# A change to a kernel

A Trainium2 kernel in raw Bass. Each change is traced through the code before it is run; then its result is given, and at the end why.

## The inputs

From the reference program:

~~~python
D_MODEL = 1024
BATCH = 1
SEQ = 1024
DEPTH = 2
SSD_HEADS = 8
SSD_HEAD_DIM = 64
SSD_GROUPS = 2
SSD_STATE = 128
SSD_CONV = 5
SSD_CHUNK = 128
SSD_INNER = SSD_HEADS * SSD_HEAD_DIM
SSD_XBC = SSD_INNER + 2 * SSD_GROUPS * SSD_STATE
GMLP_GROUPS = 4
GMLP_GROUP_DIM = 64
GMLP_WIDTH = GMLP_GROUPS * GMLP_GROUP_DIM
GMLP_CHUNK = 128
ATTN_HEADS = 4
ATTN_HEAD_DIM = 64
ATTN_WIDTH = ATTN_HEADS * ATTN_HEAD_DIM
ATTN_WINDOWS = (128, 512, 2048)
ATTN_DILATIONS = (1, 4, 16)
REL_BUCKETS = 32
REL_MAX_DISTANCE = 1024
MIX_WIDTH = SSD_INNER + GMLP_WIDTH + ATTN_WIDTH
IN_WIDTHS = (SSD_XBC, SSD_INNER, 2 * SSD_HEADS, GMLP_WIDTH, GMLP_WIDTH, ATTN_WIDTH, ATTN_WIDTH, ATTN_WIDTH)
IN_WIDTH = SSD_XBC + SSD_INNER + 2 * SSD_HEADS + 2 * GMLP_WIDTH + 3 * ATTN_WIDTH
FFN_DIM = 2816
FFN_CONV = 3
NORM_EPS = 1e-6
NEG_INF = -1e30
kernel_name = 'hybrid_ssd_gmlp_dilated_attn_encoder'
_drawn_inputs = setup_inputs
def setup_inputs(seed: int = 0) -> dict:
    key = jax.random.key(seed)
    ks = jax.random.split(key, 24)
    nrm = lambda k, shape, scale: jax.random.normal(k, shape, jnp.float32) * scale
    dt0 = jnp.exp(jax.random.uniform(ks[5], (DEPTH, 2, SSD_HEADS), jnp.float32,
                                     math.log(1e-3), math.log(1e-1)))
    return {
        'x': nrm(ks[0], (BATCH, SEQ, D_MODEL), 1.0),
        'mix_norm_gain': 1.0 + nrm(ks[1], (DEPTH, D_MODEL), 0.02),
        'w_in': nrm(ks[2], (DEPTH, D_MODEL, IN_WIDTH), D_MODEL ** -0.5),
        'ssd_conv_w': nrm(ks[3], (DEPTH, SSD_CONV, SSD_XBC), SSD_CONV ** -0.5),
        'ssd_conv_b': nrm(ks[4], (DEPTH, SSD_XBC), 0.02),
        'ssd_dt_bias': dt0 + jnp.log(-jnp.expm1(-dt0)),
        'ssd_a_log': jnp.log(jax.random.uniform(ks[6], (DEPTH, 2, SSD_HEADS), jnp.float32, 1.0, 16.0)),
        'ssd_d': 1.0 + nrm(ks[7], (DEPTH, SSD_HEADS), 0.02),
        'ssd_out_gain': 1.0 + nrm(ks[8], (DEPTH, SSD_INNER), 0.02),
        'gmlp_v_gain': 1.0 + nrm(ks[9], (DEPTH, GMLP_WIDTH), 0.02),
        'gmlp_w_s': nrm(ks[10], (DEPTH, GMLP_GROUPS, GMLP_CHUNK, GMLP_CHUNK), GMLP_CHUNK ** -0.5),
        'gmlp_b_s': 1.0 + nrm(ks[11], (DEPTH, GMLP_GROUPS, GMLP_CHUNK), 0.02),
        'attn_q_gain': 1.0 + nrm(ks[12], (DEPTH, ATTN_HEAD_DIM), 0.02),
        'attn_k_gain': 1.0 + nrm(ks[13], (DEPTH, ATTN_HEAD_DIM), 0.02),
        'rel_bias_table': nrm(ks[14], (REL_BUCKETS, ATTN_HEADS), 0.2),
        'w_out': nrm(ks[15], (DEPTH, MIX_WIDTH, D_MODEL), MIX_WIDTH ** -0.5),
        'ffn_norm_gain': 1.0 + nrm(ks[16], (DEPTH, D_MODEL), 0.02),
        'ffn_w_up': nrm(ks[17], (DEPTH, D_MODEL, 2 * FFN_DIM), D_MODEL ** -0.5),
        'ffn_conv_w': nrm(ks[18], (DEPTH, FFN_CONV, 2 * FFN_DIM), FFN_CONV ** -0.5),
        'ffn_conv_b': nrm(ks[19], (DEPTH, 2 * FFN_DIM), 0.02),
        'ffn_w_down': nrm(ks[20], (DEPTH, FFN_DIM, D_MODEL), FFN_DIM ** -0.5),
    }
def setup_inputs(seed=0):
    import zlib
    import numpy as np
    out = dict(_drawn_inputs(seed))
    spreads = {}
    factors = {'ssd_d': 7.777,
     'ssd_out_gain': 3.649,
     'gmlp_v_gain': 7.428,
     'gmlp_b_s': 7.479,
     'attn_q_gain': 8.0,
     'attn_k_gain': 8.0,
     'rel_bias_table': 4.821,
     'ffn_norm_gain': 3.344,
     'ffn_conv_b': 3.377}
    for name, (base, spread) in spreads.items():
        noise = np.random.default_rng([zlib.crc32(name.encode()), seed]).standard_normal(out[name].shape)
        drawn = base * np.exp(spread * noise) if base else spread * noise
        out[name] = __import__('jax').numpy.asarray(drawn.astype(out[name].dtype))
    for name, factor in factors.items():
        out[name] = (out[name] * factor).astype(out[name].dtype)
    return out
~~~

## The kernel

This version passes the check below. Parts that the changes do not touch are left out, as marked.

~~~python
import concourse.bass as bass
from concourse import mybir
from contextlib import ExitStack
import numpy as np
F32 = mybir.dt.float32
F32R = mybir.dt.float32r
ALU = mybir.AluOpType
ACT = mybir.ActivationFunctionType
AX = mybir.AxisListType
P = 128
DEPTH, SEQ, DM = 2, 1024, 1024
KT = DM // P
NT = SEQ // P
# ... lines 14 to 63 left out
W_ORDER = [(dt, th) for part in range(2) for th in range(2) for dt in range(part * 4, part * 4 + 4)]
# ... lines 65 to 104 left out
def trunk(nc, xT, xtok, wst, params, consts, onehot, lnrow, table, outT):
# ... lines 106 to 114 left out
    with ExitStack() as ctx:
        top = [-(-nc.sbuf_base // 32) * 32]
        def place(name, shape, at=None, dt=F32):
            size = 4 * int(np.prod(shape[1:]))
            if at is None:
                at = top[0]
                top[0] += -(-size // 32) * 32
            return nc.alloc_sbuf_tensor_at(name, shape, dt, offset=at)
# ... lines 123 to 126 left out
        CST = place("CST", [P, 4 * P + 20])
# ... lines 128 to 153 left out
        NACS = place("NACS", [P, NT, 16])
        QGN = place("QGN", [P, 1])
        ident, tri_f, tri_b, ones = (CST[:, i * P:(i + 1) * P] for i in range(4))
# ... lines 157 to 163 left out
        HL = place("HL", [P, KT, SEQ], h_at + KT * SEQ * 4, F32R)
        x_at = top[0]
        top[0] += KT * SEQ * 4
        X = place("X", [P, KT, SEQ], x_at)
        XL = place("XL", [P, KT, SEQ], x_at, F32R)
        KX = place("KX", [P, AH_, SEQ], x_at, F32R)
        QH = place("QH", [P, AH_, SEQ], x_at + 4 * AH_ * SEQ, F32R)
        YT = place("YT", [P, NT, INNER + GW], x_at)
        YA = place("YA", [P, 2, SEQ], x_at + 4 * NT * (INNER + GW))
        u_at = top[0]
        assert u_at + 57376 <= nc.sbuf_top, (u_at + 57376, nc.sbuf_top)
        ACC = place("ACC", [P, SEQ], u_at)
        SQ = place("SQ", [P, 4, HALF], u_at + 4096)
        HF = place("HF", [P, 4, HALF], u_at + 12288)
        RB = place("RB", [P, HALF], u_at + 20480)
        SQV = place("SQV", [P, DM], u_at + 32768)
        ROW = place("ROW", [AH_, 2 * SEQ], u_at + 40992)
        OH = place("OH", [NBUCK, 2 * SEQ], u_at + 49184)
        XTOK = place("XTOK", [P, NT, DM], u_at)
        SQT = place("SQT", [P, 2, DM], u_at + 32768)
        KN = place("KN", [P, NT, AW], u_at)
        QN = place("QN", [P, NT, AW], u_at + 8192)
        VX = place("VX", [P, NT, AH_, 2 * AD], u_at + 16384, F32R)
        JUNK8 = place("JUNK8", [P, NT, AW], u_at + 32768)
        PAD = place("PAD", [P, 2, SEQ + 4], u_at + 32768)
        CV = place("CV", [P, 2, SEQ], u_at + 40992)
        KL = place("KL", [P, 2, SEQ], u_at + 49184, F32R)
        QL = place("QL", [P, 2, SEQ], u_at + 49184, F32R)
        TOE = place("TOE", [P, 2, SEQ], u_at)
        PTX = place("PTX", [P, 2, NT, P], u_at + 8192, F32R)
        LG = place("LG", [P, 2, SEQ], u_at + 32768)
        ST = place("ST", [P, 2, 4, UC], u_at + 40992)
# ... lines 196 to 201 stand in the diff
        CVG = place("CVG", [P, 2, SEQ], u_at)
        CVV = place("CVV", [P, 2, SEQ], u_at + 8192)
        RAWB = place("RAWB", [P, 2, 1024], u_at + 16384)
        TMP = place("TMP", [P, 3, HALF], u_at + 24576)
        QS = place("QS", [P, HALF], u_at + 30720)
        UU = place("UU", [P, HALF], u_at + 32768)
        T2H = place("T2H", [P, 4, HALF], u_at + 34816, F32R)
        T1H = place("T1H", [P, 4, HALF], u_at + 43008, F32R)
        AR = place("AR", [P, 8, 2, HALF], u_at + 24576, F32R)
        ARL = place("ARL", [P, 8, 2, HALF], u_at + 24576)[:, :, 1]
        m_at = [h_at]
        def work(name, shape):
            t = place(name, shape, m_at[0])
            m_at[0] += 4 * int(np.prod(shape[1:]))
            assert m_at[0] <= x_at
            return t
        BW = work("BW", [P, NT, INNER])
        CURF = work("CURF", [P, INNER])
        XS = work("XS", [P, 2, INNER])
        BC = work("BC", [P, 2, GROUPS, P])
        XW = work("XW", [P, INNER])
        seg_at = m_at[0]
        SEG = [work("SEG0", [P, 4, 4, P]), SEG1]
        XWA = place("XWA", [P, 2, INNER], seg_at)
        BSTA = place("BSTA", [P, 2, GROUPS * STATE], seg_at + 2 * 4 * INNER)
        Y1 = work("Y1", [P, INNER])
        Y2 = work("Y2", [P, INNER])
        Y3 = work("Y3", [P, INNER])
        MHL = place("MHL", [P, 2, 4, P], m_at[0], F32R)
        IDR = place("IDR", [P, P], m_at[0] + 4096, F32R)
        FAR = place("FAR", [P, 2, P], m_at[0] + 4608, F32R)
        SEL = place("SEL", [P, 16], m_at[0] + 5632, F32R)
# ... lines 234 to 236 left out
        PS = ctx.enter_context(nc.psum_tensor("PS", [P, 8, HALF], F32))
# ... lines 238 to 243 left out
        xsq_act, xsq_dve, dve_step = sem("xsq_act"), sem("xsq_dve"), sem("dve_step")
# ... lines 245 to 267 left out
        acst_full, rows_full, far_step = sem("acst_full"), sem("rows_full"), sem("far_step")
        t_full, bst_ready, xs_ready = sem("t_full"), sem("bst_ready"), sem("xs_ready")
        ab_full, curf_ready, y12_done, gt_done = sem("ab_full"), sem("curf_ready"), sem("y12_done"), sem("gt_done")
        far_ready, ldt_ready = sem("far_ready"), sem("ldt_ready")
        y3_ready, p_step = sem("y3_ready"), sem("p_step")
        exp_ready, w_masked, yo_full, sf_full = sem("exp_ready"), sem("w_masked"), sem("yo_full"), sem("sf_full")
# ... lines 274 to 285 left out
        att_done = sem("att_done")
# ... lines 287 to 299 left out
        def bank(b, n=1):
            return PS[:, b, :] if n == 1 else PS[:, b:b + n, :].rearrange("p a b -> p (a b)")
# ... lines 302 to 322 left out
        def per_head(t, w=HD):
            return t.unsqueeze(2).to_broadcast((P, t.shape[1], w))
# ... lines 325 to 327 left out
        def _(sp):
# ... lines 329 to 348 left out
            def toe(l, j):
                i, h = divmod(j, AH_)
# ... lines 351 to 373 left out
            def act_load(l, i):
                th, k = divmod(i, FT)
                sp.dma_start(ARL[:, RING[i % 8]], act_d[k][:, half(th)]).then_inc(ar_full[i // 2 % 4], 16)
            def feed(l):
# ... lines 378 to 402 left out
                for d in range(4, 2 * NG):
                    th, last = divmod(d - 4, NG)
# ... lines 405 to 414 left out
            for l in range(DEPTH):
                if l == 0:
# ... lines 417 to 420 left out
                    for h in range(AH_):
                        sp.dma_start(toe_rows[:, h, :], row_d[h:h + 1, :].to_broadcast((P, 2 * SEQ))
# ... lines 423 to 456 left out
                for part in range(2):
                    sp.wait_ge(yn_ready, l * NT + 6 + 2 * part)
                    sp.wait_ge(yt_full, 2 + l * NT + 6 + 2 * part)
                    k = slice(part * 4, part * 4 + 4)
                    sp.dma_start(X[:, k], (xspill if l else xT)[:, k]).then_inc(x_back[part], 16)
# ... lines 462 to 468 left out
        def _(pool):
            pool.sem_inc(w_ready, 2)
            step = Steps(pool, p_step)
            def split(u, s, skipped):
                for hf in range(2):
# ... lines 474 to 483 left out
                    nc.gpsimd.tensor_tensor(lo, raw, hi.bitcast(F32), ALU.subtract).then_inc(w_ready, 1)
# ... lines 485 to 488 left out
            def combined(l, s):
# ... lines 490 to 496 left out
                TT(s2, s1, a11, ALU.subtract).then_inc(sa_done, 1)
                TT(s3, a11, a21, ALU.subtract).then_inc(sa_done, 1)
                def low(i, t):
                    pool.wait_ge(sh_done, n * PR + i + 1)
                    return TT(ring(WL, s * PR + i), t, ring(WH, s * PR + i).bitcast(F32), ALU.subtract
                              ).then_inc(sw_ready, 1)
                low(0, a11)
                low(1, s2)
                low(2, s1)
                pool.wait_ge(sw_ready, n * PR + 3)
                TT(s1, a12, s2, ALU.subtract).then_inc(sa_done, 1)
                low(3, s3)
                low(4, a12)
                low(5, s1)
                low(6, a22)
# ... lines 512 to 550 left out
        def _(pe):
            def mm3(out, ws, xs, first, last, before=None, onto=False):
                (wh, wl), (xh, xl) = ws, xs
                ins = nc.tensor.matmul(out, wh, xh, start=first, stop=False, skip_group_check=onto)
                if before is not None:
                    ins.then_inc(before, 1)
                nc.tensor.matmul(out, wh, xl, start=False, stop=False, skip_group_check=onto)
                return nc.tensor.matmul(out, wl, xh, start=False, stop=last, skip_group_check=onto)
# ... lines 559 to 569 left out
            def norm_back(n, th):
                pe.wait_ge(rs_ready, 4 + 2 * (n - 1) + th + 1)
                for t in range(4):
                    last = nc.tensor.matmul(PS[:, norm_at(n, th), t * P:(t + 1) * P],
                                            IR[:, th, t:t + 1].to_broadcast((P, P)), ident, start=True, stop=True)
# ... lines 575 to 594 left out
            def second_unit(l, u, s):
                unit_ready(l, u)
                for f in range(4):
                    ct, th = divmod(f, 2)
# ... lines 599 to 653 left out
            def first_keys_unit():
                def turn(i):
                    th, k = divmod(i, KT)
# ... lines 657 to 661 left out
                    for t in range(4):
                        last = nc.tensor.transpose(PS[:, XT_BANK[i % 4], t * P:(t + 1) * P],
                                                   XTOK[:, th * 4 + t, k * P:(k + 1) * P], ident)
# ... lines 665 to 684 left out
            for s in (chunk_done, yss_ready, ra_done, yl_ready, yh_ready,
                      yt_full, act_ready, exp_ready, curf_ready, y12_done,
                      w_masked, ab_full, yd_full, yz_ready):
                pe.sem_inc(s, 1)
            for s in (exp_ready, yz_ready, yd_full, w_masked, yt_full, yl_ready):
                pe.sem_inc(s, 1)
            for l in range(DEPTH):
# ... lines 692 to 702 left out
                def heads_turn(f):
# ... lines 704 to 709 left out
                    for t in range(NT):
                        last = nc.tensor.transpose(
                            PS[:, 6 + t // 4, (t % 4) * P:(t % 4 + 1) * P],
                            (KN, QN)[f // 2][:, t, f % 2 * P:(f % 2 + 1) * P], ident)
# ... lines 714 to 722 left out
                def decays():
                    pe.wait_ge(dta_ready, l + 1)
                    for d, tri in enumerate((tri_f, tri_b)):
                        nc.tensor.matmul(PS[:, 5, d * 64:(d + 1) * 64], tri, DTA[:, :, d * 8:(d + 1) * 8],
                                         start=(d == 0), stop=True, skip_group_check=True)
                    nc.tensor.matmul(PS[:, 5, 128:256], ones, DTA[:], start=False, stop=True,
                                     skip_group_check=True).then_inc(acs_full, 1)
                def decays_turn():
                    pe.wait_ge(acs_ready, l + 1)
                    nc.tensor.transpose(PS[:, 4, 0:P], ACS[:].rearrange("p c e -> p (c e)"), ident).then_inc(acst_full, 1)
                between = {2: lambda: heads_turn(3), 6: decays, 8: decays_turn}
                for f in range(2 * XBC_T):
                    if f in between:
                        between[f]()
                    u, (ct, th) = QKV_U + f // 4, divmod(f % 4, 2)
# ... lines 738 to 742 left out
                def scores(j):
                    i, h = divmod(j, AH_)
# ... lines 745 to 753 left out
                def turn(j):
# ... lines 755 to 758 left out
                    for t in range(NT):
                        last = nc.tensor.transpose(PS[:, 4 + t // 4, (t % 4) * P:(t % 4 + 1) * P],
                                                   LG[:, j % 2, t * P:(t + 1) * P], ident)
                    last.then_inc(pt_full, 1)
                def values(j):
                    i, h = divmod(j, AH_)
# ... lines 765 to 772 left out
                def fold_head(j):
                    i, h = divmod(j, AH_)
                    if h == 0 and l * NT + i:
                        pe.wait_ge(att_done, l * NT + i)
# ... lines 777 to 782 left out
                def gates(first, end):
                    for x in range(first, end):
                        j, k = divmod(x, KT)
# ... lines 786 to 796 left out
                    gates(G_AT[j], G_AT[j + 1])
                    if j + 1 < STEPS:
                        scores(j + 1)
                    turn(j)
                    if j:
                        values(j - 1)
                    if j >= 2:
                        fold_head(j - 2)
                gates(G_AT[STEPS], STEPS * KT)
                pe.wait_ge(a_full, a0 + A_UP)
                pe.sem_inc(w_used, 1)
                def ra_turn(i):
                    par = (i + 1) % 2
                    for j in range(6):
                        last = nc.tensor.transpose(PS[:, 3 * par + j // 4, (j % 4) * P:(j % 4 + 1) * P],
                                                   back(i)[:, j, :], ident)
                    last.then_inc(ra_t_full, 1)
                def ra_state(i, first=False):
                    n, par = l * LINKS + i, (i + 1) % 2
                    pe.wait_ge(ra_bst, n + 1)
                    pe.wait_ge(ra_xw, n + 1)
                    if not first:
                        pe.wait_ge(ra_done, n)
                    for g in range(GROUPS):
                        last = nc.tensor.matmul(PS[:, 2 + 3 * par, g * 256:(g + 1) * 256],
                                                BSTA[:, par, g * P:(g + 1) * P],
                                                XWA[:, par, g * 256:(g + 1) * 256], start=True, stop=True)
                    last.then_inc(ra_s_full, 1)
                def rows_twice():
                    pe.wait_ge(ldt_ready, l + 1)
                    for part in range(2):
                        for low in range(2):
                            last = nc.tensor.matmul(PS[low * 64:low * 64 + 64, 6, part * P:(part + 1) * P],
                                                    ident[:, part * 64:part * 64 + 64], par_("w_dt"),
                                                    start=True, stop=True, skip_group_check=True)
# ... lines 832 to 837 stand in the diff
                fold_head(STEPS - 2)
                pe.wait_ge(a_free, 4 + a0 + A_UP)
                pe.wait_ge(lg_ready, sb + STEPS)
                tile_in(0)
                ra_turn(0)
                pe.wait_ge(ra_t_full, l * LINKS + 1)
                pe.sem_inc(xbs_used, 1)
                tile_in(1)
                ra_turn(1)
                fold_head(STEPS - 1)
                rows_twice()
                ra_state(0, first=True)
                pe.wait_ge(ra_t_full, l * LINKS + 2)
                pe.sem_inc(xbs_used, 1)
                for i in range(2, LINKS):
                    tile_in(i)
                    ra_turn(i)
# ... lines 855 to 860 stand in the diff
                    for g in range(GROUPS):
                        last = nc.tensor.matmul(PS[:, 1, (2 + g) * P:(3 + g) * P], XBS[:, par, 4 + g, :],
                                                XBS[:, par, 6 + g, :], start=True, stop=True)
                    last.then_inc(t_full, 1)
                def sums(n, j):
                        g, d = divmod(j, 2)
                        pe.wait_ge(exp_ready, n * 4 + j + 1)
                        nc.tensor.matmul(bank(2 + j % 2), IDR[:, :],
                                         FAR[:, d, :].unsqueeze(1).to_broadcast((P, 4, P)),
                                         start=True, stop=False, skip_group_check=True)
# ... lines 871 to 878 stand in the diff
                    if c:
                        pe.wait_ge(curf_ready, 1 + l * LINKS + c)
                        pe.wait_ge(y12_done, 1 + l * LINKS + c - 1)
                    if not end:
                        pe.wait_ge(y2_ready, l * LINKS + c)
                    for d in range(0 if c else 1, 1 if end else 2):
                        for g in range(GROUPS):
                            cols = slice(g * 256, (g + 1) * 256)
                            st = CURF[:, cols] if d == 0 else BW[:, c + 1, cols]
                            last = nc.tensor.matmul(PS[:, 5 + d, cols], XBS[:, par, 6 + g, :], st,
                                                    start=True, stop=True)
                    last.then_inc(yo_full, 1)
                    sums(n, 2)
                    sums(n, 3)
                    pe.wait_ge(vn_ready, n + 1)
                    for g in range(GG):
                        nc.tensor.matmul(PS[:, 7, g * HD:(g + 1) * HD], par_("w_s", g * P, (g + 1) * P),
                                                ST[:, c // 4, c % 4, g * HD:(g + 1) * HD], start=(g == 0), stop=False,
                                                skip_group_check=True)
                    nc.tensor.matmul(PS[:, 7, 0:GW], BST[0:68], GRP[0:68].unsqueeze(2).to_broadcast((68, GG, HD)),
                                     start=False, stop=True, skip_group_check=True).then_inc(mx_full, 1)
                    pe.wait_ge(yo_full, n + 1)
                    pe.sem_inc(xbs_used, 1)
                    if not end:
                        pe.wait_ge(xbs_full[1 - par], 16 * (l * 6 + 2 + i2 + par + 1))
                        pe.wait_ge(bst_ready, n + 1)
                        chunk_turn(i2, 1 - par)
                        pe.wait_ge(bst_ready, n + 1)
                        pe.wait_ge(xw_ready, l * LINKS + c + 1)
                        pe.wait_ge(gt_done, n + 1)
                        for g in range(GROUPS):
                            last = nc.tensor.matmul(PS[:, 7, g * 256:(g + 1) * 256], BC[:, 0, g, :],
# ... lines 911 to 916 left out
                    for g in range(GROUPS):
                        pe.wait_ge(w_masked, 2 + n * 2 + g + 1)
                        for h in range(4):
                            e = g * 4 + h
                            last = nc.tensor.matmul(PS[:, 4, e * HD:(e + 1) * HD], SEG[par][:, 2 * g, h, :],
# ... lines 922 to 933 left out
                def y_turn(c):
                    n, par = l * NT + c, c % 2
                    pe.wait_ge(yl_ready, 1 + n)
                    for k in (4, 5, 6, 7, 0, 1, 2, 3):
# ... lines 938 to 941 left out
                        last = nc.tensor.transpose(PS[:, 2 * par + k // 4, (k % 4) * P:(k % 4 + 1) * P], tile, ident)
# ... lines 943 to 946 left out
                for i, (dt, th) in enumerate(W_ORDER):
                    u, ct = divmod(dt, 2)
# ... lines 949 to 1048 left out
        def _(act):
# ... lines 1050 to 1065 left out
            def high_norm(n, th, first, end):
                for k in range(first, end):
                    i = (2 * n + th) * KT + k
                    act.wait_ge(hf_ready, i + 1 - 2 * KT)
                    A(HH[:, k, half(th)], X[:, k, half(th)] if n % 2 else HF[:, i % 4, :], ACT.Copy).then_inc(hh_ready, 1)
            def token_out(l, f):
                act.wait_ge(a_full, l * A_FILLS + f + 1)
                m, t = divmod(f, NT)
                if m < 2:
                    A((KN, QN)[m][:, t, :], PS[:, A_BANK[f], 0:AW], ACT.Copy).then_inc(a_free, 1)
                else:
                    A(VX[:, t, :, 0:AD], PS[:, A_BANK[f], 0:AW].rearrange("p (h e) -> p h e", h=AH_), ACT.Copy
                      ).then_inc(vh_ready, 1)
            def first_norm():
# ... lines 1080 to 1085 left out
                def token_root(p):
                    th, q = divmod(p, 2)
                    act.wait_ge(inv_ready, p + 1)
                    A(IR[:, th, 2 * q:2 * q + 2], MS[:, th, 2 * q:2 * q + 2], ACT.Sqrt).then_inc(rs_ready, 1)
                def token_scaled(t):
                    act.wait_ge(rs_ready, t // 2 + 1)
                    A(XTOK[:, t], XTOK[:, t], ACT.Copy, scale=IR[:, t // 4, t % 4:t % 4 + 1]).then_inc(xn_act, 1)
                def high_turned(i):
                    th, k = divmod(i, KT)
                    act.wait_ge(xt_full, i + 1)
                    A(HH[:, k, half(th)], bank(XT_BANK[i % 4]), ACT.Copy, scale=par_("mix_gain", k, k + 1)
# ... lines 1097 to 1122 left out
            def mix_norm(n, b_value, high):
# ... lines 1124 to 1126 left out
                A(RB[:], bank(norm_at(n, 0)), ACT.Copy).then_inc(rb_ready, 1)
# ... lines 1128 to 1155 left out
            for l in range(DEPTH):
# ... lines 1157 to 1164 left out
                def heads_high(f):
                    act.wait_ge(qt_full, l * 4 + f + 1)
                    for h in range(f % 2 * 2, f % 2 * 2 + 2):
                        A((KX, QH)[f // 2][own(h), h, :], bank(6, 2)[own(h)], ACT.Copy,
# ... lines 1169 to 1193 left out
                def tap(ti):
                    if ti >= 2:
                        act.wait_ge(conv_done, l * XBC_T + ti - 1)
                    for th in range(2):
                        act.wait_ge(a_full, a0 + A_XBC + 2 * ti + th + 1)
                        A(PAD[:, ti % 2, 2 + th * HALF:2 + (th + 1) * HALF], bank(th), ACT.Copy).then_inc(a_free, 1)
# ... lines 1200 to 1202 left out
                    A(CV[:, ti % 2, :], PAD[:, ti % 2, 2:2 + SEQ], ACT.Identity,
                      scale=par_("conv_w", ti * CONV + 2, ti * CONV + 3),
                      bias=par_("conv_b", ti, ti + 1)).then_inc(tap_done, 1)
# ... lines 1206 to 1211 left out
                def softplus():
                    act.wait_ge(u_ready, l + 1)
                    A(EA[:], par_("a_log"), ACT.Exp)
                    step.then(A(SPL[:], U[:], ACT.Abs))
                    step.then(A(SPL[:], SPL[:], ACT.Exp, scale=-1.0))
                    A(SPL[:], SPL[:], ACT.Ln, bias=1.0).then_inc(sp_ready, 1)
                def decays():
                    act.wait_ge(acs_ready, l + 1)
                    A(LDT[:], U[:], ACT.Ln)
                    A(EACS[:], ACS[:], ACT.Exp)
                    A(CDEC[:], CDEC[:], ACT.Exp)
                    step.then(A(DEC[:], DEC[:], ACT.Exp))
# ... lines 1224 to 1243 left out
                def exps(j):
                    i, h = divmod(j, AH_)
                    act.wait_ge(lg_ready, sb + j + 1)
                    A(LG[:, j % 2, :], LG[:, j % 2, :], ACT.Exp, scale=-1.0, bias=MN[:, h:h + 1],
                      accum_out=RSUM[:, i % 2, h:h + 1]).then_inc(pr_ready, 1)
                def evac(j):
# ... lines 1250 to 1252 left out
                    A(PTX[:, 0].rearrange("p a b -> p (a b)"), bank(4, 2), ACT.Copy).then_inc(pta_ready, 1)
                def dense_out(j):
                    q, t = divmod(j, 4)
# ... lines 1256 to 1261 left out
                    A(ST[:, q % 2, t, :], PS[:, A_BANK[A_TOK + j], 0:UC], ACT.Copy).then_inc(a_free, 1)
                def gate(q):
                    act.wait_ge(a_free, 4 + a0 + A_TOK + 4 * q + 4)
                    A(ST[:, q % 2], ST[:, q % 2], ACT.Silu if q < 4 else ACT.Gelu_apprx_tanh).then_inc(st_done, 1)
                    act.wait_ge(st_done, l * 8 + q + 1)
                    if q < 6:
                        act.dma_start(tok_d[q // 2, :, q % 2 * 4:q % 2 * 4 + 4, :], ST[:, q % 2]
                                      ).then_inc(tok_out[q % 2], 16)
                def gate_square(n):
                    if n:
                        act.wait_ge(gv_done, l * NT + n)
                    A(GSQ[:], ST[:, n // 4, n % 4, :], ACT.Square, accum_out=VSS[:, n:n + 1]).then_inc(gv_done, 1)
                exps(0)
                def gates_out(first, end):
                    for t in gates_done(first, end):
                        dense_out(t)
                gates_out(0, G_FIRST)
                for j in range(STEPS):
                    gates_out(G_AT[j], G_AT[j + 1])
                    if j + 1 < STEPS:
                        exps(j + 1)
                    evac(j)
                    if j == 0:
                        silu_out(7)
                    for t in gates_done(G_AT[j], G_AT[j + 1]):
                        if t % 4 == 3:
                            gate(t // 4)
                gates_out(G_AT[STEPS], STEPS * KT)
                for i in range(LINKS):
                    n, par = l * LINKS + i, (i + 1) % 2
                    act.wait_ge(ra_t_full, n + 1)
                    A(BSTA[:, par, :], PS[:, 1 + 3 * par, 0:GROUPS * STATE], ACT.Copy).then_inc(ra_bst, 1)
                    if i == 0:
                        gate(7)
                    if i == 2:
# ... lines 1297 to 1303 stand in the diff
                        act.wait_ge(bst_zero, l + 1)
                        for low in range(2):
# ... lines 1306 to 1311 stand in the diff
                    if i == 5:
                        act.wait_ge(inverse_ready, 3 * l + 1)
                        A(VR[:], VSS[:], ACT.Sqrt).then_inc(root_ready, 1)
                        nc.scalar.preload_act_table(ACT.Exp)
                def square_sums(c):
                    act.wait_ge(yz_ready, 2 + l * NT + c + 1)
                    act.wait_ge(yss_ready, 1 + l * NT + c)
                    for g in range(GROUPS):
                        last = A(JUNK[:, g], YT[:, c, g * 256:(g + 1) * 256], ACT.Square,
                                 accum_out=YSS[:, c, g:g + 1])
                    last.then_inc(yss_ready, 1)
                def v_scaled(c):
                    if c % 4 == 0:
                        act.wait_ge(vg_ready, l * 2 + c // 4 + 1)
                    A(ST[:, c // 4, c % 4, :], ST[:, c // 4, c % 4, :], ACT.Copy, scale=VR[:, c:c + 1]
                      ).then_inc(vn_ready, 1)
                act.wait_ge(root_ready, 3 * l + 1)
                act.wait_ge(ldt_ready, l + 1)
                act.wait_ge(far_ready, l + 1)
                for c in range(NT):
                    n, par = l * NT + c, c % 2
                    act.wait_ge(t_full, n + 1)
                    act.wait_ge(yz_ready, n + 1)
                    A(XS[:, par], bank(0), ACT.Copy).then_inc(xs_ready, 1)
                    act.wait_ge(w_masked, 2 + n * 2)
                    if c:
# ... lines 1338 to 1352 stand in the diff
                        act.wait_ge(yo_full, n + 1)
                        act.wait_ge(chunk_done, 1 + n)
                        for h in range(HEADS):
                            cols = slice(h * HD, (h + 1) * HD)
                            last = A(Y2[:, cols], PS[:, 6, cols], ACT.Copy, scale=EACS[:, c, 8 + h:9 + h])
                        last.then_inc(y2_ready, 1)
                    if c:
                        square_sums(c - 1)
                act.wait_ge(inverse_ready, 3 * l + 2)
                A(YR[:, 0:NT - 1], YSS[:, 0:NT - 1], ACT.Sqrt).then_inc(root_ready, 1)
                act.wait_ge(yz_ready, 2 + (l + 1) * NT)
                for c in range(NT):
                    if c == 2:
                        square_sums(NT - 1)
                    if c == 4:
                        act.wait_ge(inverse_ready, 3 * l + 3)
                        A(YR[:, NT - 1:NT], YSS[:, NT - 1:NT], ACT.Sqrt).then_inc(root_ready, 1)
                    act.wait_ge(yt_full, 2 + l * NT + c + 1)
                    A(HH[:, :, c * P:(c + 1) * P], bank(2 * (c % 2), 2).rearrange("p (k n) -> p k n", k=KT), ACT.Copy
                      ).then_inc(yh_ready, 1)
                nc.scalar.preload_act_table(ACT.Sqrt)
                ffn_norm(2 * l + 1, 4 + b0 + BF)
                v0, g0 = l * 2 * NG, l * NG
                def cast(v, i):
                    s = v - STD
                    n = l * SU + s
                    j = s * PR + i
                    if j < 8:
                        act.wait_ge(cb_ready, 2 * v0 + (2 if j < 4 else 4))
                    else:
                        act.wait_ge(sp_done, l * SU * PR + j - 7)
                    if i in (0, 4, 6):
# ... lines 1385 to 1389 left out
                    A(ring(WH, j), (a11, s2, s1, s3, a12, s1, a22)[i], ACT.Copy).then_inc(sh_done, 1)
                def first_copy(v):
# ... lines 1392 to 1394 left out
                    A(QS[:], bank(4 * (v % 2)), ACT.Copy).then_inc(first_copied, 1)
                def tap(v, ct):
# ... lines 1397 to 1400 left out
                    A((CVG, CVV)[v % 2][:, ct, :], hidden(v, ct), ACT.Identity, scale=w[1], bias=w[3]
# ... lines 1402 to 1405 left out
                def high(d):
                    act.wait_ge(ar_full[d % 4], 32 * pair_uses(l, d))
                    for i in (2 * d, 2 * d + 1):
                        A(AR[:, RING[i % 8], 0], ARL[:, RING[i % 8]], ACT.Copy).then_inc(f_hi, 1)
                act.wait_ge(tc_done, l * 4 + 3)
                A(T2H[:], quad(X, 0, 0), ACT.Copy).then_inc(th_done, 1)
                A(T1H[:], quad(X, 0, 1), ACT.Copy).then_inc(th_done, 1)
# ... lines 1413 to 1422 left out
                A(quad(HH, 0, 1), quad(X, 1, 1), ACT.Copy).then_inc(th_done, 1)
                cast(STD, 4)
                cast(STD, 5)
                A(quad(HL, 0, 1), quad(X, 1, 0), ACT.Copy).then_inc(th_done, 1)
# ... lines 1427 to 1457 left out
        def _(dve):
# ... lines 1459 to 1489 left out
            def low_norm(n, th, k):
                i = (2 * n + th) * KT + k
                dve.wait_ge(hh_ready, i + 1)
                TT(HL[:, k, half(th)], X[:, k, half(th)] if n % 2 else HF[:, i % 4, :], HH[:, k, half(th)].bitcast(F32),
                   ALU.subtract).then_inc(h_ready, 1)
# ... lines 1495 to 1500 left out
            def first_norm():
# ... lines 1502 to 1507 left out
                def token_mean(p):
                    th, q = divmod(p, 2)
# ... lines 1510 to 1518 left out
                def low_turned(i):
                    th, k = divmod(i, KT)
                    dve.wait_ge(hh_ready, i + 1)
                    gain = par_("mix_gain", k, k + 1)
                    STT(HL[:, k, half(th)], bank(XT_BANK[i % 4]), gain, HH[:, k, half(th)].bitcast(F32),
                        ALU.mult, ALU.subtract).then_inc(h_ready, 1)
# ... lines 1525 to 1543 left out
            def mix_norm(n, add, low):
# ... lines 1545 to 1551 left out
                low(NG + 3)
                scale_on(n, 0, 0, KT + 1)
                for d in range(NG + 4, 2 * NG):
                    low(d)
# ... lines 1556 to 1589 left out
            for l in range(DEPTH):
# ... lines 1591 to 1598 left out
                TT(dt_weights(WL), w_dt, dt_weights(WH).bitcast(F32), ALU.subtract).then_inc(wdt_ready, 1)
# ... lines 1600 to 1605 left out
                def value_low(t):
# ... lines 1607 to 1610 left out
                    TT(VX[:, t, :, AD:2 * AD], PS[:, A_BANK[2 * NT + t], 0:AW].rearrange("p (h e) -> p h e", h=AH_),
                       VX[:, t, :, 0:AD].bitcast(F32), ALU.subtract).then_inc(a_free, 1)
                def heads_low(f):
                    lo, hi, gain = ((KL, KX, par_("k_gain")), (QL, QH, QGN))[f // 2]
                    for x in range(2):
                        h = f % 2 * 2 + x
                        dve.wait_ge(qh_ready, l * 2 * AH_ + 2 * f + x + 1)
                        STT(lo[own(h), h // 2, :], bank(6, 2)[own(h)], gain[own(h)],
                            hi[own(h), h, :].bitcast(F32), ALU.mult, ALU.subtract).then_inc(qt_ready, 1)
                for m in range(2):
# ... lines 1621 to 1631 left out
                    TT(q, q, QSS[:, m].unsqueeze(2).to_broadcast((P, NT * AH_, AD)), ALU.mult).then_inc(qn_ready, 1)
# ... lines 1633 to 1656 left out
                STT(DTA[:], DT[:], -1.0, EA[:].unsqueeze(1).to_broadcast((P, NT, 16)), ALU.mult, ALU.mult
# ... lines 1658 to 1667 left out
                TT(DEC[:], tot, ACS[:], ALU.subtract).then_inc(acs_ready, 1)
# ... lines 1669 to 1673 left out
                TT(NACS[:], LDT[:], ACS[:], ALU.subtract).then_inc(ldt_ready, 1)
# ... lines 1675 to 1690 left out
                def evac(j):
                    dve.wait_ge(pta_ready, sb + j + 1)
                    TT(PTX[:, 1].rearrange("p a b -> p (a b)"), bank(4, 2),
                       PTX[:, 0].rearrange("p a b -> p (a b)").bitcast(F32), ALU.subtract).then_inc(ptd_ready, 1)
                def low_query(j):
                    i, h = divmod(j, AH_)
# ... lines 1697 to 1704 left out
                def take(i):
                    n = l * NT + i
                    dve.wait_ge(fold_done, (n + 1) * AH_)
                    if n:
                        dve.wait_ge(att_done, n)
                    step.then(nc.vector.reciprocal(RC[:], RSUM[:, i % 2]))
                    TT(YA[:, :, i * P:(i + 1) * P].rearrange("p f (x e) -> p f x e", x=2),
                       PS[:, 7, 0:AW].rearrange("p (f x e) -> p f x e", f=2, x=2),
                       RC[:].rearrange("p (f x) -> p f x", f=2).unsqueeze(3).to_broadcast((P, 2, 2, AD)), ALU.mult
                       ).then_inc(att_done, 1)
                TT(FOLD[:], ident[:, 0:AD], ident[:, AD:2 * AD], ALU.add)
                nc.vector.memset(QSL[:].bitcast(F32), 0.0).then_inc(pad_zero, 1)
                dve.wait_ge(pad_zero, 3 * l + 3)
                for j in range(AH_):
                    low_query(j)
                logits(0)
                conv5(7)
                for j in range(STEPS):
                    if j + 1 < STEPS:
                        logits(j + 1)
                    if j + AH_ < STEPS:
                        low_query(j + AH_)
                    if j:
                        summed(j - 1)
                    if j >= 5 and (j - 2) % AH_ == 3:
                        take((j - 2) // AH_)
                    evac(j)
                def by_decay(t, c):
                    return t[:, c, 8:16].unsqueeze(2).to_broadcast((P, HEADS, HD))
                def state_in(i):
                    dve.wait_ge(ra_t_full, l * LINKS + i + 1)
                    par = (i + 1) % 2
                    TT(XWA[:, par].rearrange("p (h e) -> p h e", h=HEADS),
                       bank(3 * par).rearrange("p (h e) -> p h e", h=HEADS), by_decay(WST, NT - 1 - i), ALU.mult
                       ).then_inc(ra_xw, 1)
                dve.wait_ge(a_free, 4 + a0 + A_UP)
                state_in(0)
                nc.vector.memset(BST[:].bitcast(F32), 0.0).then_inc(bst_zero, 1)
                summed(STEPS - 1)
                take(NT - 1)
                def gate_sums():
                    dve.wait_ge(gv_done, (l + 1) * NT)
                    step.then(TS(VSS[:], VSS[:], 1.0 / GW, EPS, ALU.mult, ALU.add))
                    nc.vector.reciprocal(VSS[:], VSS[:]).then_inc(inverse_ready, 1)
# ... lines 1749 to 1755 stand in the diff
                        last = STT(low, PS[64:P, 6, 0:2 * P].rearrange("p (a n) -> p a n", a=2),
                                   fourth[64:P, h:h + 1], low.bitcast(F32), ALU.mult, ALU.subtract)
                    last.then_inc(far_ready, 1)
                for i in range(LINKS):
                    n, par, c = l * LINKS + i, (i + 1) % 2, NT - 1 - i
                    if i + 1 < LINKS:
                        state_in(i + 1)
                    if i:
                        dve.wait_ge(ra_done, 1 + n)
                        step.then(TT(BW[:, c, :].rearrange("p (h e) -> p h e", h=HEADS),
                                     BW[:, c + 1, :].rearrange("p (h e) -> p h e", h=HEADS), by_decay(CDEC, c), ALU.mult))
                    dve.wait_ge(ra_s_full, n + 1)
                    if i:
                        ins = TT(BW[:, c, :], BW[:, c, :], bank(2 + 3 * par), ALU.add)
                    else:
                        ins = nc.vector.tensor_copy(BW[:, c, :], bank(2 + 3 * par))
                    ins.then_inc(ra_done, 1)
                    if i == 4:
                        gate_sums()
                        far()
                for q in range(2):
                    TT(ST[:, q], ST[:, q], par_("v_gain").unsqueeze(1).to_broadcast((P, 4, GW)), ALU.mult
                       ).then_inc(vg_ready, 1)
                def y_inverse(first, end):
                    dve.wait_ge(yss_ready, 1 + l * NT + end)
                    step.then(TS(YSS[:, first:end], YSS[:, first:end], 1.0 / 256, EPS, ALU.mult, ALU.add))
                    nc.vector.reciprocal(YSS[:, first:end], YSS[:, first:end]).then_inc(inverse_ready, 1)
                def normalise(c):
                    if c in (0, NT - 1):
                        dve.wait_ge(root_ready, 3 * l + 2 + c // (NT - 1))
                    dve.wait_ge(yt_full, 1 + l * NT + c)
                    for g in range(GROUPS):
# ... lines 1788 to 1792 left out
                for i2 in range(NT // 2):
                    for par in range(2):
                        c = i2 * 2 + par
                        n, k = l * NT + c, l * LINKS + c
                        def heads(t, lo):
                            return t[:, c, lo:lo + 8].unsqueeze(2).to_broadcast((P, HEADS, HD))
                        def by_head(t):
                            return t.rearrange("p (h e) -> p h e", h=HEADS)
                        def masked():
                            dve.wait_ge(bst_ready, n + 1)
                            for g in range(GROUPS):
                                dve.wait_ge(exp_ready, 2 + n * 4 + 2 * g + 2)
                                step.then(TT(SEG[par][:, 2 * g], SEG[par][:, 2 * g], SEG[par][:, 2 * g + 1], ALU.add))
                                TT(SEG[par][:, 2 * g], SEG[par][:, 2 * g], BC[:, 1, g, :].unsqueeze(1).to_broadcast((P, 4, P)),
# ... lines 1807 to 1838 left out
                def low_part(c):
                    dve.wait_ge(yh_ready, 1 + l * NT + c + 1)
                    cols = slice(c * P, (c + 1) * P)
                    TT(HL[:, :, cols], bank(2 * (c % 2), 2).rearrange("p (k n) -> p k n", k=KT),
                       HH[:, :, cols].bitcast(F32), ALU.subtract).then_inc(yl_ready, 1)
# ... lines 1844 to 1855 left out
                def add_down(i):
                    th, dt = divmod(i, KT)
# ... lines 1858 to 1867 left out
                combo.then(TT(quad(X, 1, 1), quad(X, 1, 1), quad(X, 0, 1), ALU.subtract))
                combo.then(TT(quad(X, 0, 1), quad(X, 0, 1), quad(X, 0, 0), ALU.subtract))
                combo.then(TT(quad(X, 0, 0), quad(X, 0, 0), quad(X, 1, 1), ALU.add))
                combo.then(TT(quad(X, 1, 0), quad(X, 1, 0), quad(X, 0, 0), ALU.subtract))
                def low_combo(i):
# ... lines 1873 to 1875 left out
                    TT(quad(XL, k, th), quad(X, k, th), hi.bitcast(F32), ALU.subtract).then_inc(t_ready, 1)
# ... lines 1877 to 1885 left out
                def low(d):
                    for i in (2 * d, 2 * d + 1):
                        dve.wait_ge(f_hi, l * 2 * FT + i + 1)
                        TT(AR[:, RING[i % 8], 1], ARL[:, RING[i % 8]], AR[:, RING[i % 8], 0].bitcast(F32), ALU.subtract
# ... lines 1890 to 1898 left out
                for v in range(STD, 2 * NG):
# ... lines 1900 to 1914 left out
                    if v == 2 * NG - 1:
                        low(0)
# ... lines 1917 to 1922 left out
                for d in range(1, NG + 3):
                    low(d)
                if l + 1 < DEPTH:
                    mix_norm(2 * l + 2, add_down, low)
                else:
                    for i in range(KT):
                        add_down(i)
                    for d in range(NG + 3, 2 * NG):
                        low(d)
# ... lines 1932 to 1949 left out
def weight_stream(w_in, w_out, w_up, w_down):
    def cols(w, a):
        return w[:, a:a + UC].reshape(2, 4, P, UC).transpose(0, 2, 1, 3).reshape(2, P, 1024)
    def rows(w, a):
        return w[a:a + UC].reshape(2, P, DM)
    units = []
    for l in range(DEPTH):
        dt0 = XBC_T * P + INNER
        after = dt0 + 16
# ... lines 1959 to 1963 left out
        units += [cols(w_up[l], part * FFN + g * UC) for g in range(NG) for part in range(2)]
        units += [rows(w_down[l], g * UC) for g in range(NG)]
# ... lines 1966 to 1997 left out
        par=parameters(i), consts=chip_constants(), onehot=onehot, lnrow=lnrow, table=i["rel_bias_table"])
# ... lines 1999 to 2006 left out
~~~

## The check

Each version is built for the chip and then run in the instruction-level simulator with its race detector on. The run must end, and the outputs must be finite and agree with the reference within bounds. A version can fail by a data race, a semaphore race, a deadlock, NaN or inf, wrong values, a read of memory that it has not written, or a refusal by the build. The simulator fills memory that was never written with NaN and refuses most reads of bytes that still belong to an earlier tile.

## Change 1, to the kernel above

~~~diff
--- before.py
+++ after.py
@@ -196,6 +196,8 @@
         SEG1 = place("SEG1", [P, 4, 4, P], u_at)
         YN = place("YN", [P, 2, INNER], u_at + 20480)
         ZG = place("ZG", [P, 2, 3, UC], u_at + 8192)
+        NRM = place("NRM", [P, 2, P], u_at + 24576, F32R)
+        SID = place("SID", [P, 64], u_at + 25600, F32R)
         JUNK = place("JUNK", [P, GROUPS, 256], u_at + 16384)
         XBS = place("XBS", [P, 2, XBC_T, P], u_at + 49184)
         XBR = place("XBR", [P, 2, XBC_T, P], u_at)
@@ -832,6 +834,14 @@
                         last = nc.tensor.matmul(PS[part * 64:part * 64 + GG, 6, 2 * P:3 * P], par_("b_s"), ident,
                                                 start=True, stop=True, skip_group_check=True)
                     last.then_inc(rows_full, 1)
+                def bias_rows():
+                    pe.wait_ge(att_done, (l + 1) * NT)
+                    for part in range(2):
+                        for low in range(2):
+                            last = nc.tensor.matmul(PS[low * 64:low * 64 + 64, 7, (2 + part) * P:(3 + part) * P],
+                                                    NACS[:].rearrange("p c e -> p (c e)")[:, part * 64:part * 64 + 64],
+                                                    ident, start=True, stop=True, skip_group_check=True)
+                    last.then_inc(rows_full, 1)
                 def tile_in(i):
                     pe.wait_ge(xbs_full[i % 4], 16 * (l * (6, 6, 2, 1)[i % 4] + i // 4 + 1))
                 values(STEPS - 1)
@@ -855,6 +865,8 @@
                     pe.wait_ge(ra_t_full, l * LINKS + i + 1)
                     pe.sem_inc(xbs_used, 1)
                     ra_state(i - 1)
+                    if i == 2:
+                        bias_rows()
                 def chunk_turn(i2, par):
                     for j in range(6):
                         nc.tensor.transpose(PS[:, j // 4, (j % 4) * P:(j % 4 + 1) * P], XBS[:, par, j, :], ident)
@@ -871,8 +883,11 @@
                         part, c = divmod(n % NT, 4)
                         rows = c * 4 + d * 2 + g
                         nc.tensor.matmul(bank(2 + j % 2), SEL[:, rows:rows + 1].to_broadcast((P, P)),
-                                         MHL[:, part].rearrange("p h n -> p (h n)"), start=False, stop=True,
-                                         skip_group_check=True).then_inc(ab_full, 1)
+                                         MHL[:, part].rearrange("p h n -> p (h n)"), start=False, stop=False,
+                                         skip_group_check=True)
+                        nc.tensor.matmul(bank(2 + j % 2), NRM[:, part],
+                                         SID[:, 4 * rows:4 * rows + 4].unsqueeze(2).to_broadcast((P, 4, P)),
+                                         start=False, stop=True, skip_group_check=True).then_inc(ab_full, 1)
                 def chunk(i2, par, end):
                     c = i2 * 2 + par
                     n = l * NT + c
@@ -1297,7 +1312,7 @@
                         A(IDR[:], ident, ACT.Copy)
                         A(SEL[:], fours, ACT.Copy)
                         A(GRP[:], fourth, ACT.Copy)
-                        act.wait_ge(rows_full, l + 1)
+                        act.wait_ge(rows_full, 2 * l + 1)
                         for h in range(4):
                             last = A(MHL[:, :, h, :], PS[:, 6, 0:2 * P].rearrange("p (a n) -> p a n", a=2), ACT.Copy,
                                      scale=fourth[:, h:h + 1])
@@ -1306,6 +1321,9 @@
                             rows = slice(64 * low, 64 * low + GG)
                             last = A(BST[rows], PS[rows, 6, 2 * P:3 * P], ACT.Copy)
                         last.then_inc(far_step, 1)
+                    if i == 3:
+                        act.wait_ge(rows_full, 2 * l + 2)
+                        A(NRM[:].rearrange("p a n -> p (a n)"), PS[:, 7, 2 * P:4 * P], ACT.Copy).then_inc(far_step, 1)
                     if 1 <= i <= 4:
                         for t in range(2):
                             gate_square(2 * i - 2 + t)
@@ -1338,15 +1356,10 @@
                         act.wait_ge(sf_full, l * LINKS + c)
                     A(BC[:].rearrange("p a g n -> p (a g n)"), bank(1), ACT.Copy).then_inc(bst_ready, 1)
                     for j in range(4):
-                        g, d = divmod(j, 2)
                         act.wait_ge(ab_full, 1 + n * 4 + j + 1)
                         if j == 0:
                             act.wait_ge(yd_full, n + 1)
-                        for h in range(4):
-                            e = d * 8 + g * 4 + h
-                            last = A(SEG[par][:, j, h, :], PS[:, 2 + j % 2, h * P:(h + 1) * P], ACT.Exp,
-                                     bias=NACS[:, c, e:e + 1])
-                        last.then_inc(exp_ready, 1)
+                        A(SEG[par][:, j].rearrange("p h n -> p (h n)"), bank(2 + j % 2), ACT.Exp).then_inc(exp_ready, 1)
                         if j == 1:
                             v_scaled(c)
                     if c < LINKS:
@@ -1749,7 +1762,10 @@
                 def far():
                     for d, tri in enumerate((tri_f, tri_b)):
                         TS(FAR[:, d, :], tri, 1.0, 1e30, ALU.subtract, ALU.mult)
-                    dve.wait_ge(far_step, l + 1)
+                    dve.wait_ge(far_step, 2 * l + 2)
+                    TT(SID[:], ident[:, 0:64], ident[:, 64:P], ALU.add)
+                    TT(NRM[64:P].rearrange("p a n -> p (a n)"), PS[64:P, 7, 2 * P:4 * P],
+                       NRM[64:P].rearrange("p a n -> p (a n)").bitcast(F32), ALU.subtract)
                     TT(BST[64:64 + GG], PS[64:64 + GG, 6, 2 * P:3 * P], BST[64:64 + GG].bitcast(F32), ALU.subtract)
                     for h in range(4):
                         low = MHL[64:P, :, h, :]
~~~

### Trace

**Step 1, the hunks.**
- Placement: `NRM` [P,2,P] F32R at u_at+24576, 1024 bytes. `SID` [P,64] F32R at u_at+25600, 256 bytes.
- PE: `bias_rows` waits `att_done`, writes bank 7 columns 256..511, increments `rows_full`. It is called at i == 2 after `ra_state(1)`.
- PE `sums`: the MHL matmul becomes a middle member. A third matmul, NRM by SID, closes the group and increments `ab_full`.
- ACT: the wait on `rows_full` becomes 2l+1. At i == 3 it waits 2l+2, copies bank 7 into NRM and increments `far_step`.
- ACT chunk loop: four Exps with `bias=NACS[...]` become one Exp over the whole bank.
- DVE `far`: the wait becomes 2l+2, then SID and the low half of NRM are written.

**Step 2, are the new bytes free?** The range is 24576..25856 from u_at. VX is 8·4·128·4 = 16384 bytes at 16384, so it covers the range. YN is 4096 bytes at 20480 and ends at 24576 exactly. ZG ends at 14336, JUNK at 18432, SEG1 and XBR at 8192, and ST starts at 40992. TMP and AR cover the range, but in the feed-forward phase.

The live neighbour is therefore VX. PE passes `pe.wait_ge(att_done, (l + 1) * NT)`, which needs `take(NT-1)`, which needs `fold_done` (l+1)·NT·4. The last fold follows the last `values` on PE, where matmuls complete in program order. ACT writes NRM only after `rows_full` 2l+2, so VX is dead. DVE writes SID after `far_step` 2l+2, further down the same chain. VX is filled again per layer in both halves (`token_out`, `value_low`), so nothing persistent is lost.

TMP and AR in the feed-forward depend on results that PE makes after the last `sums`; their exact waits are in left-out lines.

**Step 3, bank 7 at `bias_rows`.** Could a fold or a reader still be there? `take` reads `PS[:, 7, 0:AW]` and increments `att_done` on that instruction, so the full count means all eight reads have ended. The links use banks 0,1,3,4 for turns and 2,5 for states; rows_twice uses 6. No group is open in bank 7, so `start=True`, which the Trainium skill's PSUM page says clears the bits of the whole bank on the written quadrants but not the data, harms nothing. The four matmuls write (rows 0..63, 64..127) × (columns 256..383, 384..511): every byte that the ACT copy reads is written. NACS is behind `pe.wait_ge(ldt_ready, l + 1)` in `rows_twice`, earlier on PE.

**Step 4, who touches bank 7 next.** ACT reads at i == 3 and DVE subtracts after `far_step` 2l+2, so the two reads never overlap. The next PE write is the gMLP matmul in chunk 0. Before it, `sums(n, 2)` waits `exp_ready` ≥ 4n+3. With two initial increments, that needs one Exp of this layer, and ACT reached its Exps only past `act.wait_ge(far_ready, l + 1)`. `far_ready` rides on the last DVE instruction of `far`, after the NRM subtraction in a strict FIFO. Ordered.

**Step 5, counts.** `rows_full`, layer 0: rows_twice gives 1, bias_rows 2; ACT waits 1 and 2. Layer 1: 3 and 4, waits 3 and 4. `far_step`: ACT increments at i == 2 and i == 3, so 2 and 4, and DVE waits 2 and 4. Each has one producing engine, so no other increment can meet a wait. `ab_full` still moves once per `sums`, and `exp_ready` once per j.

**Step 6, can it lock?** PE at i == 2 waits for `take(NT-1)`. DVE reaches that after `state_in(0)` (needs ra_turn(0)), the memset and `summed(STEPS-1)`. `take` needs `fold_head(STEPS - 1)`, issued before rows_twice. None of it needs PE past i == 2. ra_state(1) needs `ra_done` 1 and `ra_xw` 2, from DVE link 0, already past take; PE needed those before too.

ACT at i == 3 first waits `ra_t_full` 4, which PE makes after bias_rows. DVE at i == 4 runs gate_sums, needing ACT's squares up to i == 4; these need `ra_t_full` 5. PE's turn 4 comes after ra_state(2), whose `ra_done` need is met at DVE link 1. ACT waits on nothing from `far` until after its links. No cycle.

**Step 7, the arithmetic.** bias_rows gives out[m, n] = NACS[n, part·64+m], in both 64-row halves. ACT rounds all rows to F32R; DVE turns rows 64..127 into value minus rounded value. SID[k, m] = ident[k,m] + ident[k,m+64], one where k mod 64 = m. The third matmul yields, for output partition m and column block h, high plus low of NACS[m, part·64 + 4·rows + h].

With rows = 4c+2d+g (c within the part), the index is 64·part+16c+8d+4g+h. The removed line used `NACS[:, c, e]` with e = 8d+4g+h, flat index 16·c_full+e. Trips: chunk 0, j=0 gives 0..3; chunk 5, j=2 (g=1,d=0) gives part 1, rows 5, so 64+20 = 84 = 16·5+4; chunk 7, j=3 gives rows 15, columns 60..63 of SID, the last four. All match.

**Step 8, range and accuracy.** Does -1e30 spoil a live entry? FAR is 0 where tri is 1, and the other entries stay near -1e30, so Exp gives 0. Live entries were already a PSUM row sum plus an fp32 bias; now the second term is a high and low pair, the form MHL already has. Would an infinite NACS become NaN through ident's zeros? `A(LDT[:], U[:], ACT.Ln)` takes a softplus result. The smallest bias is about ln(1e-3), near -7; with projections of order one, it stays well above where ln(1+e) rounds to zero. Finite.

**Step 9, groups and operands.** Banks 2 and 3: the first matmul has `start=True`, then two accumulate onto the same 512 columns. The MHL matmul's `stop=False` is without effect on data. The new moving operand is 4×128 = 512 columns, one bank. Its stride-0 innermost form is that of the GRP operand. NRM and SID are both F32R, and their writers output F32R. bias_rows pairs F32 with F32. DVE's subtraction has one PSUM input and one SBUF input, all at partition 64; the SID add has both SBUF inputs at partition 0. Exp over [128,512] reads one bank and writes 512 contiguous elements of SEG.

**Step 10, PE's first read of NRM and SID.** `sums(0,0)` could pass `exp_ready` on the initial count. Its real guard lies in left-out lines. The same matmul group reads MHL, whose low rows come from the last four STTs of `far`, issued after both new DVE writes. Any guard that covers MHL covers NRM and SID.

**Step 11, weighing.** No fault appeared. The riskiest new access is the overwrite of VX and bank 7 while attention drains, closed by `pe.wait_ge(att_done, (l + 1) * NT)`. Some doubt stays with the unprinted feed-forward and PE guards. The forecast is that the version should pass.

Verdict before the run: it passes the check (chance of passing: 87 in 100).

### Result

The version passed the check. It also gave the right result on a Trainium2 chip.

## Why change 1 passed

A near version failed with a data race:

~~~text
PsumBankConflict: PSUM bank conflict (core 0): DVE READ(PS) and the earlier PE WRITE(PS) both use PSUM bank 7, partitions 0-31, and nothing orders them: the earlier instruction is PE instruction #2523 and engine DVE is only synchronized with PE instructions through #2516.
Prior Instruction I-5498 :  PE Matmult out=[dt.float32@PS_set+3968:[[4096, 64], [1, 128]]] in=[dt.float32@CST_53_set:[[532, 128], [1, 128]], dt.float32@NACS_80_set+64:[[128, 128], [1, 64]]] start_tensor_calc=True stop_tensor_calc=True tile_size=(128, 64) tile_position=(0, 0) 
[cut]
~~~

From that version to this one (the hunks that bear on the fault; 3 others are left out):

~~~diff
--- before.py
+++ after.py
@@ -832,9 +832,14 @@
                                                     ident[:, part * 64:part * 64 + 64], par_("w_dt"),
                                                     start=True, stop=True, skip_group_check=True)
-                            nc.tensor.matmul(PS[low * 64:low * 64 + 64, 7, (2 + part) * P:(3 + part) * P],
-                                             NACS[:].rearrange("p c e -> p (c e)")[:, part * 64:part * 64 + 64], ident,
-                                             start=True, stop=True, skip_group_check=True)
                         last = nc.tensor.matmul(PS[part * 64:part * 64 + GG, 6, 2 * P:3 * P], par_("b_s"), ident,
                                                 start=True, stop=True, skip_group_check=True)
+                    last.then_inc(rows_full, 1)
+                def bias_rows():
+                    pe.wait_ge(att_done, (l + 1) * NT)
+                    for part in range(2):
+                        for low in range(2):
+                            last = nc.tensor.matmul(PS[low * 64:low * 64 + 64, 7, (2 + part) * P:(3 + part) * P],
+                                                    NACS[:].rearrange("p c e -> p (c e)")[:, part * 64:part * 64 + 64],
+                                                    ident, start=True, stop=True, skip_group_check=True)
                     last.then_inc(rows_full, 1)
                 def tile_in(i):
@@ -861,4 +866,6 @@
                     pe.sem_inc(xbs_used, 1)
                     ra_state(i - 1)
+                    if i == 2:
+                        bias_rows()
                 def chunk_turn(i2, par):
                     for j in range(6):
~~~

The easiest place to break is bank 7 as attention ends. DVE's `take(NT - 1)` reads `PS[:, 7, 0:AW]`, columns 0 to 255, while the new matmuls write columns 256 to 511. Disjoint columns do not help: the Trainium skill's PSUM page has two engines collide by bank × quadrant, and the message reports a bank.

In the near version the NACS matmuls stood in `rows_twice()`, right after `fold_head(STEPS - 1)`, with no wait on the read. The message's write is at PS+3968, which is 7·512 + 384, with NACS+64: part 1, low 0. It does not name the reading line; likely it is `take(NT - 1)`. Counting the matmuls of `rows_twice()` back from #2523, seven of them, leaves #2516 as the last instruction before them, which fits the last fold that `take` waits for.

Here `pe.wait_ge(att_done, (l + 1) * NT)` precedes the writes, and `att_done` is incremented by the read itself. The call also follows `ra_state(1)`, whose `ra_xw` wait needs `state_in(1)`, issued on DVE after that `take`. The wait alone in the old place, or the new place without the wait, is not run. The rule comes from the skill page and the message.

The trace in hindsight. The forecast was right. Step 3 decided it: it asked whether a reader could still be in bank 7 and closed this with the `att_done` wait; step 4 ordered the later readers and writer.

Step 6 is false twice. "its `ra_done` need is met at DVE link 1": `ra_done` starts at 1 by `pe.sem_inc`, so in layer 0 `ra_state(2)` needs 2, given by link 0. "needs `ra_done` 1 and `ra_xw` 2, from DVE link 0": `ra_done` 1 is the initial increment; only `ra_xw` 2 comes from link 0. The absence of a cycle stands.

Step 10 rested on a guard in left-out lines, step 2 partly on the feed-forward's unseen waits, and step 8 on an estimate of the softplus range. The pass and the correct chip result settle these for the tested inputs.

To carry over. When a change puts new matmul output into unused columns of a PSUM bank, find the last read or write of any part of that bank, in the quadrants written, by each other engine, and check that PE waits, directly or through another engine's wait, for a semaphore that this access, or a later compute instruction of that engine, increments, or that an explicit drain of that engine stands between the access and the signal that PE waits for.
